# A change to a kernel

A Trainium2 kernel in Tile. Each change is traced through the code before it is run; then its result is given, and at the end why.

## The inputs

From the reference program:

~~~python
D_MODEL = 1024
BATCH = 1
SEQ = 1024
DEPTH = 2
CHUNK = 64
Q_BLOCK = 128
FOX_HEADS = 8
FOX_HEAD_DIM = 64
FOX_WIDTH = FOX_HEADS * FOX_HEAD_DIM
POOL_WINDOWS = (2, 4, 8, 16)
POOL_GROUPS = len(POOL_WINDOWS)
POOL_WIDTH = D_MODEL - FOX_WIDTH
POOL_GROUP_DIM = POOL_WIDTH // POOL_GROUPS
EVEN_IN_WIDTH = 3 * FOX_WIDTH + FOX_HEADS + POOL_WIDTH
LRU_WIDTH = D_MODEL
LRU_HEADS = 4
LRU_HEAD_DIM = LRU_WIDTH // LRU_HEADS
CONV_WIDTH = 4
LRU_C = 8.0
D_FF = -(-8 * D_MODEL // (3 * 256)) * 256
RMS_EPS = 1e-6
DEPTH_2 = 1
MLSTM_HEADS = 4
MLSTM_WIDTH = D_MODEL
MLSTM_HEAD_DIM = MLSTM_WIDTH // MLSTM_HEADS
MLSTM_CHUNK = 128
S5_WIDTH = D_MODEL // 2
S5_GROUP = 16
S5_GROUPS = S5_WIDTH // S5_GROUP
S5_STATE = 64
DT_MIN = 0.001
DT_MAX = 0.1
N_BRANCHES = 2
NORM_EPS = 1e-6
IN_TOTAL = 3 * MLSTM_WIDTH + 2 * MLSTM_HEADS + 2 * S5_WIDTH + N_BRANCHES * D_MODEL
_first_inputs = second_inputs
_narrow_inputs = second_inputs
_drawn_inputs = setup_inputs
def setup_inputs(seed=0):
    out = dict(first_inputs(seed))
    for name, value in second_inputs(seed + 1).items():
        if name != "x":
            out[name + "_2"] = value
    return out
def setup_inputs(seed=0):
    import zlib
    import numpy as np
    out = dict(_drawn_inputs(seed))
    spreads = {}
    factors = {'od_b_a': 22.238, 'od_b_x': 8.0, 'b_i_2': 3.681, 'b_glu_2': 2.885}
    for name, (base, spread) in spreads.items():
        noise = np.random.default_rng([zlib.crc32(name.encode()), seed]).standard_normal(out[name].shape)
        drawn = base * np.exp(spread * noise) if base else spread * noise
        out[name] = __import__('jax').numpy.asarray(drawn.astype(out[name].dtype))
    for name, factor in factors.items():
        out[name] = (out[name] * factor).astype(out[name].dtype)
    return out
~~~

## The kernel

This version passes the check below. Parts that the changes do not touch are left out, as marked.

~~~python
from contextlib import ExitStack
import numpy as np
import concourse.bass as bass
import concourse.tile as tile
from concourse import mybir
from concourse._compat import with_exitstack
from concourse.masks import make_identity
F32 = mybir.dt.float32
F32R = mybir.dt.float32r
BF16 = mybir.dt.bfloat16
AF = mybir.ActivationFunctionType
ALU = mybir.AluOpType
AX = mybir.AxisListType
PSUM = bass.MemoryType.PSUM
D = 1024
NT = 8
T = 512
NH = 2
FFT = 22
EPS = 1e-6
NEG = -1e30
GATE, UP, DOWN = 0, 22, 0
I32 = mybir.dt.int32
PI = 3.141592653589793
MAGIC = 12582912.0
# ... lines 26 to 36 stand in the diff
        self.dp = P("dram", space=bass.MemoryType.DRAM)
        c = self.cp
        self.ident = c.tile([128, 128], F32, name="ident")
        make_identity(nc, self.ident)
        self.ones2 = c.tile([128, 2], F32, name="ones2")
        nc.vector.memset(self.ones2, 1.0)
        self.pv = c.tile([128, io["pv"].shape[1]], F32, name="pvt")
        nc.sync.dma_start(self.pv, io["pv"])
# ... lines 45 to 66 stand in the diff
    def col(self, name, k, n=1):
        o = self.io["pvmap"][name] + k
        return self.pv[:, o:o + n]
    def _t(self, shape, dt, tag, bufs, name):
        return self.p.tile(list(shape), dt, tag=tag, bufs=bufs, name=name)
    def t4(self, name, shape=(128, 2, T), dt=F32R):
        return self._t(shape, dt, "t4", self.nslots, name)
    def t2(self, name, shape=(128, T), dt=F32, tag="t2", bufs=None):
        return self._t(shape, dt, tag, bufs or self.nt2, name)
    def small(self, name, shape, dt=F32, bufs=2):
        return self._t(shape, dt, name, bufs, name)
    def ps(self, name, shape=(128, T), dt=F32):
        return self.pp.tile(list(shape), dt, tag="ps", bufs=3, name=name)
    def pa(self, name, shape=(128, T), dt=F32):
        return self.pp.tile(list(shape), dt, tag="pa", bufs=3, name=name)
    def pn(self, name, shape=(128, T), dt=F32):
        return self.pp.tile(list(shape), dt, tag="pn", bufs=2, name=name)
# ... lines 84 to 95 stand in the diff
    def mm3(self, ps, sp, xs, ks=None, wk0=0):
        nc = self.nc
        n = len(xs)
        for k in range(n):
            h, l = sp[:, 0, wk0 + k], sp[:, 1, wk0 + k]
            nc.tensor.matmul(ps, h, xs[k][:, 0], start=k == 0, stop=False)
            nc.tensor.matmul(ps, h, xs[k][:, 1], start=False, stop=False)
            nc.tensor.matmul(ps, l, xs[k][:, 0], start=False, stop=k == n - 1)
    def split(self, src, name, scale=1.0, dst=None):
        nc = self.nc
        t = dst if dst is not None else self.t4(name)
        nc.scalar.activation(t[:, 0], src, AF.Copy, scale=scale)
        if scale == 1.0:
            nc.vector.tensor_tensor(t[:, 1], src, f(t[:, 0]), ALU.subtract)
        else:
            nc.vector.scalar_tensor_tensor(t[:, 1], src, scale, f(t[:, 0]), ALU.mult, ALU.subtract)
        return t
    def sumsq(self, xs):
        acc = None
        for x in xs:
            for i in range(2):
                acc = self.sumsq_step(acc, x[:, i])
        return acc
    def sumsq_step(self, acc, src):
        nc = self.nc
        q = self.t2("sq", tag="sq", bufs=2)
        nc.scalar.activation(q, src, AF.Square)
        if acc is not None:
            nc.vector.tensor_tensor(q, q, acc, ALU.add)
        return q
    def colsum(self, ss):
        pst = self.pn("sst")
# ... lines 128 to 138 stand in the diff
        nc.vector.reciprocal(r, s)
        t = self.small("nt", [128, 4])
        nc.vector.tensor_tensor(t, v, r, ALU.mult)
        nc.vector.tensor_tensor(t, t, r, ALU.mult)
        nc.vector.tensor_scalar(t, t, -0.5, 1.5, ALU.mult, ALU.add)
        nc.vector.tensor_tensor(r, r, t, ALU.mult)
        return r
    def bcast(self, r):
        pb = self.pn("rb")
        for b in range(4):
            self.nc.tensor.transpose(pb[:, 128 * b:128 * b + 128], r[:, b:b + 1].to_broadcast([128, 128]), self.ident)
        return pb
    def norm_steps(self, x, r, gname, gi, out):
        nc = self.nc
        pb = self.bcast(r)
        for k in range(NT):
            hf = self.t2("hf", tag="hf", bufs=2)
# ... lines 156 to 161 left out
    def norm_apply(self, x, r, gname, gi):
        out = []
        self.drain(self.norm_steps(x, r, gname, gi, out))
        return out
    def finish_steps(self, h, m, ss, gname, gi, stats=True):
# ... lines 167 to 169 left out
        rs = self.rstd(ss, 1.0 / D)
        yield
        pb = self.bcast(rs)
        x, s2 = self.x[h], None
        for k in range(NT):
# ... lines 175 to 178 left out
            if stats:
                s2 = self.sumsq_step(s2, xa)
# ... lines 181 to 186 left out
    def finished(self):
        self.drain(self.fin)
    def x_spill(self, h):
        self.store_x(self.xres[h], self.x[h])
        self.x[h] = None
    def x_back(self, h):
        self.x[h] = self.load_x(self.xres[h])
    def proj_out(self, w, xs):
        nc = self.nc
        m, ss = [], None
        for c in range(4):
            mt = self.t4("m", dt=F32)
            for i, sp in enumerate(self.wpair(w, c)):
                ps = self.ps("po")
                self.mm3(ps, sp, xs)
                nc.scalar.activation(mt[:, i], ps, AF.Copy)
                ss = self.sumsq_step(ss, mt[:, i])
            m.append(mt)
        return m, ss
    def ffn(self, xs, l, hook=None, groups=(6, 6, 4, 6)):
        nc, io = self.nc, self.io
        m = [self.t4("macc", dt=F32) for _ in range(4)]
        ss = None
        g0 = 0
        for gi, gn in enumerate(groups):
            hid = []
            for j in range(g0, g0 + gn, 2):
                for i in range(2):
                    pg = self.ps("pg")
                    self.mm3(pg, self.wtile(io["wg"][l, j + i]), xs)
                    th = self.t2("th")
# ... lines 218 to 224 left out
            nb = self.start(hook()) if hook and gi == len(groups) - 1 else None
            for c in range(4):
                for i, sp in enumerate(self.wpair(io["wd"][l], c, slice(g0, g0 + gn))):
                    pd = self.ps("pd")
# ... lines 229 to 237 left out
            if nb:
                self.drain(nb)
# ... lines 240 to 248 left out
    def store_x(self, dst, x):
        for k in range(4):
            self.nc.sync.dma_start(dst[256 * k:256 * k + 256].rearrange("(i p) t -> p i t", p=128), x[k])
# ... lines 252 to 255 left out
        nc.scalar.activation(e, e, AF.Exp, scale=-1.0)
# ... lines 257 to 272 left out
        sp = self.log1p_exp(lam, [128, NT])
# ... lines 274 to 286 left out
    def conv4(self, ps, wname, bname, k, halo, first, last, name):
        nc = self.nc
        w = lambda i: self.col(wname, i * NT + k)
        y = self.t2(name)
        nc.scalar.activation(y, ps, AF.Identity, scale=w(3), bias=self.col(bname, k))
        for i in range(3):
            s = 3 - i
            nc.vector.scalar_tensor_tensor(y[:, s:], ps[:, :T - s], w(i), y[:, s:], ALU.mult, ALU.add)
            if not first:
                nc.vector.scalar_tensor_tensor(y[:, :s], halo[:, i:], w(i), y[:, :s], ALU.mult, ALU.add)
        if not last:
            nc.vector.tensor_copy(halo, ps[:, T - 3:])
        return y
    def gelu2(self, ps, name, shape=(128, T)):
# ... lines 301 to 305 left out
        nc.scalar.activation(t, t, AF.Tanh, scale=0.7978845608028654)
# ... lines 307 to 310 left out
        for i, sp in enumerate(self.wpair(self.io["od_in"], 4 + hd)):
# ... lines 312 to 320 left out
        for sp in self.wpair(self.io["od_in"], hd):
# ... lines 322 to 348 left out
        nc.scalar.activation(e, e, AF.Sqrt, scale=0.25)
# ... lines 350 to 386 left out
    def xs_store(self, xs, h):
        for k in range(NT):
            self.nc.sync.dma_start(self.xsd[h][:, k], f(xs[k]))
    def xs_load(self, h):
        out = []
        for k in range(NT):
            t = self.t4("xs")
            self.nc.sync.dma_start(f(t), self.xsd[h][:, k])
            out.append(t)
        return out
    def wcols(self, src, name, nk=8, n=8):
        nc = self.nc
        raw = self.small(name + "r", [128, nk, n])
        nc.sync.dma_start(raw, src)
        sp = self.small(name, [128, 2, nk, n], F32R)
# ... lines 402 to 411 left out
        sp = self.wcols(w, "w8")
        pf = self.pn("pf")
# ... lines 414 to 416 left out
        pt = self.pn("pft")
# ... lines 418 to 425 left out
        lf = self.log_sigmoid(x, [128, 32])
        pc = self.pn("pc")
        for b in range(4):
            nc.tensor.transpose(pc[:8, 128 * b:128 * b + 128], lf[:, 8 * b:8 * b + 8], self.ident)
        cs = self.t2("cs")
# ... lines 431 to 438 left out
        nc, io = self.nc, self.io
        c0 = h * T
        ps = self.ps("pk")
# ... lines 442 to 454 left out
        ps = self.ps("pq")
# ... lines 456 to 466 left out
        ps = self.ps("pv")
        self.mm3(ps, self.wtile(io["ev_in"][8 + g]), xs)
        vf = self.t2("vf")
        nc.scalar.activation(vf, ps, AF.Copy)
        pt = self.pa("pvt")
# ... lines 472 to 474 left out
        pt = pt.rearrange("p (a d) -> p a d", d=64)
# ... lines 476 to 479 left out
    def attn(self, Q, KV, h, out):
# ... lines 481 to 503 left out
        of = self.t2("of")
        pd = self.pn("pden")
        for e in range(2):
            po = self.pn("pout")
            acc = None
            for j in range(n):
# ... lines 510 to 521 left out
                P = self.t4("P")[:, :, :w]
# ... lines 523 to 538 left out
            ac = self.split(acc, "acc")
# ... lines 540 to 552 left out
    def pool(self, xs, h, out):
        nc, io = self.nc, self.io
        pw = self.wtile(io["ev_pw"])
        for c in range(2):
            for i, sp in enumerate(self.wpair(io["ev_in"], 6 + c)):
# ... lines 558 to 570 left out
                s, lo = u, 0
                k = 1
                while k < w:
                    s2 = self.t4("us", [128, T + 16], F32)
# ... lines 575 to 587 left out
                pf = self.t2("pf")
                nc.scalar.activation(pf, pp, AF.Copy, scale=self.col("ev_pool_scale", g))
                out.append(self.split(pf, "pout"))
    def even(self, xs, h):
# ... lines 592 to 594 left out
        for g in range(4):
            for _ in self.attn_proj(xs, g, h):
                self.tick(self.TA)
            self.drain()
# ... lines 599 to 603 left out
            for hh in range(h):
                t = [self.t4("kl"), self.t4("kl"), self.t4("vl", [128, 8, 2, 64])]
                for i in range(3):
                    nc.sync.dma_start(f(t[i]).rearrange("p a b -> p (a b)") if i < 2 else f(t[i]).rearrange("p a l d -> p (a l d)"), self.kvd[hh][g][i])
                KV.append((t[:2], t[2]))
            KV.append((K, v))
# ... lines 610 to 612 left out
        self.drain()
        return out + pool
    TA = 8
    def setup_b2(self):
        nc, c = self.nc, self.cp
        self.hskip = c.tile([128, NT], F32, name="hskip")
        self.hhg = c.tile([128, NT], F32, name="hhg")
        self.hbglu = c.tile([128, 4], F32, name="hbglu")
        for t, n, w in ((self.hskip, "skip_a_2", 8), (self.hhg, "head_g_2", 8), (self.hbglu, "b_glu_2", 4)):
# ... lines 622 to 634 stand in the diff
        self.s5k = [d([128, 2, 128], F32, name=f"s5k{g}") for g in range(16)]
        self.s5r = [d([128, 2, 256], F32, name=f"s5r{g}") for g in range(16)]
        self.ubd = [d([128, 2, 4, 256], F32, name=f"ubd{k}") for k in range(4)]
        self.yd = [d([128, 4, 256], F32, name=f"yd{k}") for k in range(4)]
        self.oad = [d([128, NT, 2, T], F32, name=f"oad{h}") for h in range(NH)]
        self.xres = [d([D, T], F32, name=f"xres{h}") for h in range(NH)]
        self.rho4 = c.tile([128, 16], F32, name="rho4")
    def exp_acc(self, x):
        nc = self.nc
        S = [128, 16]
        k, r, p = (self.small("sx" + s, S) for s in "krp")
        nc.vector.tensor_scalar(k, x, 1.4426950408889634, -150.0, ALU.mult, ALU.max)
        nc.vector.tensor_scalar(k, k, 130.0, MAGIC, ALU.min, ALU.add)
        nc.vector.tensor_scalar(k, k, MAGIC, None, ALU.subtract)
# ... lines 649 to 656 left out
        ki = self.small("sxi", S, I32)
# ... lines 658 to 669 left out
    def s5_tables(self):
        nc, io = self.nc, self.io
        S = [128, 16]
        V, G = nc.vector, nc.gpsimd
# ... lines 674 to 691 left out
        t0, t1 = sm("t0"), sm("t1")
# ... lines 693 to 702 left out
        cs, sn = sm("cs"), sm("sn")
        nc.scalar.activation(sn, ang, AF.Sin)
        V.scalar_tensor_tensor(t1, ang, -1.0, ang, ALU.mult, ALU.max)
        nc.scalar.activation(cs, t1, AF.Sin, scale=-1.0, bias=self.halfpi)
# ... lines 707 to 732 left out
        qr, qi, den, nr = sm("qr"), sm("qi"), sm("den"), sm("nr")
# ... lines 734 to 749 left out
        for g0 in range(0, 16, GT):
# ... lines 751 to 768 left out
            for gi in range(GT):
# ... lines 770 to 779 left out
                pt = self.pn("s5pt", [128, 2, 128])
# ... lines 781 to 790 left out
                kf = self.t2("s5kf", [128, 128])
# ... lines 792 to 800 left out
        for g0 in range(0, 16, 2):
# ... lines 802 to 805 left out
            for k in range(8):
# ... lines 807 to 813 left out
                G.tensor_tensor(tm[0], R[:, :, 0, s], ei, ALU.mult)
                G.tensor_tensor(tm[1], R[:, :, 1, s], er, ALU.mult)
                G.tensor_tensor(R[:, :, 1, d], tm[0], tm[1], ALU.add)
                if k % 2:
                    yield
            for i in range(2):
                nc.sync.dma_start(self.s5r[g0 + i], R[:, i])
            yield
    def s5_in(self, xs, h):
        nc, io = self.nc, self.io
        for c in range(2):
            for i, sp in enumerate(self.wpair(io["w2_in"], 12 + c)):
                ps = self.ps("pub")
                self.mm3(ps, sp, xs)
                v = ps.rearrange("p (b j) -> p j b", j=4)
                u = self.t4("ub", [128, 2, 4, 128])
# ... lines 830 to 835 stand in the diff
        for gt in range(16):
            k, q = gt // 4, 32 * (gt % 4)
            UW = self.t4("s5UW", [128, 2, 512])
# ... lines 839 to 843 left out
            RM = self.t4("s5RM", [128, 2, 2, 256], F32)
            R, m3 = RM[:, 0], RM[:, 1]
            nc.sync.dma_start(R, self.s5r[gt])
            yield
            px = self.pn("s5px", [128, 2, 256])
# ... lines 849 to 877 left out
            yield
            py = self.pn("s5py", [128, 256])
            mm = nc.tensor.matmul
            mm(py, K[:, 0], U[:, 0], start=True, stop=False)
            mm(py, K[:, 0], U[:, 1], start=False, stop=False)
            mm(py, K[:, 1], U[:, 0], start=False, stop=False)
            for c in range(2):
                mm(py, O[:, c, 0], s[:, c, 0], start=False, stop=False)
                mm(py, O[:, c, 0], s[:, c, 1], start=False, stop=False)
                mm(py, O[:, c, 1], s[:, c, 0], start=False, stop=c == 1)
# ... lines 888 to 890 left out
            yield
    def mgates(self, xs, h):
# ... lines 893 to 1006 stand in the diff
            sb = slice(t0, t0 + 128)
            px = self.pa("mpx")[:, :w]
            for e in range(2):
                mm(px, ks[e][:, 0, sb], qs[e][:, 0, t0:], start=e == 0, stop=False)
# ... lines 1011 to 1105 stand in the diff
        yn, ys = [], []
        for k in range(4):
            t = self.t2("y5", [128, 4, 128])
            nc.sync.dma_start(t, self.yd[k][:, :, 128 * h:128 * h + 128])
            y = self.t2("y5n")
            G.tensor_scalar(y.rearrange("p (b i) -> p i b", i=4), t, 1.0, 0.0, ALU.mult, ALU.add)
            yn.append(y)
            ys.append(self.split(y, "y5s", 0.5))
        yb = []
        for c in range(2):
            wz = self.wpair(io["w2_in"], 14 + c)
            wg = self.wpair(io["w2_glu"], c)
            for i in range(2):
                k = 2 * c + i
                ps = self.ps("pzb")
                self.mm3(ps, wz[i], xs)
                z = self.t2("zb")
                nc.scalar.activation(z, ps, AF.Tanh, scale=0.5)
                V.scalar_tensor_tensor(z, z, 1.0, ps, ALU.add, ALU.mult)
                pg = self.ps("pgl")
                self.mm3(pg, wg[i], ys)
                t = self.t2("glu")
                nc.scalar.activation(t, pg, AF.Tanh, scale=0.5, bias=self.hbglu[:, k:k + 1])
# ... lines 1129 to 1134 stand in the diff
            pr = []
            for i in range(2):
                ps = self.ps("pg1")
                self.mm3(ps, w1[i], xs)
                t = self.t2("g1")
                nc.scalar.activation(t, ps, AF.Tanh, scale=0.5)
                pa = self.ps("pya")
# ... lines 1142 to 1147 stand in the diff
                self.mm3(ps, w2[i], xs)
                t = self.t2("g2")
                nc.scalar.activation(t, ps, AF.Tanh, scale=0.5)
                pb = self.ps("pyb")
                self.mm3(pb, wb[i], yb)
# ... lines 1153 to 1186 stand in the diff
        self.x, self.r = [None, None], [None, None]
        def load(h):
            self.x[h] = self.load_x(io["x"][:, h * T:h * T + T])
        def norm(h, gname, gi, out):
            return self.norm_steps(self.x[h], self.r[h], gname, gi, out)
        def first(h):
            load(h)
            t = self.x[h]
            return self.norm_apply(t, self.rstd(self.sumsq(t), 1.0 / D), "mix_pre_g", 0)
        xs[0] = first(0)
        for h in range(NH):
# ... lines 1198 to 1200 left out
            else:
                self.finished()
                xs[0] = self.norm_apply(self.x[0], self.r[0], "ffn_pre_g", 0)
            m, ss = self.proj_out(io["ev_out"], y)
            load(h)
            self.finish(h, m, ss, "mix_post_g", 0)
        def ffn(l, h, g, groups=(6, 6, 4, 6)):
# ... lines 1208 to 1211 left out
            m, ss = self.ffn(xs[h], l, hook, groups)
# ... lines 1213 to 1216 left out
        bg = self.start(self.s5_tables())
# ... lines 1218 to 1221 left out
        self.drain(bg)
        y, st = [[], []], {}
        for h in range(NH):
            for hd in range(4):
# ... lines 1226 to 1228 left out
                if h == 0 and hd == 1:
                    self.finished()
                    xs[1] = []
                    nb = self.start(norm(1, "mix_pre_g", 1, xs[1]))
                self.odd_rec(h, hd, st, y[h])
            if h == 0:
                self.drain(nb)
                self.x_spill(1)
                st = {}
                self.odd_conv(xs[1], 1, 0, st)
                self.odd_gate(xs[1], 0, st)
            else:
                self.finished()
                xs[0] = self.norm_apply(self.x[0], self.r[0], "ffn_pre_g", 1)
                self.x_spill(0)
            m, ss = self.proj_out(io["od_out"], y[h])
            self.x_back(h)
            self.finish(h, m, ss, "mix_post_g", 1)
        ffn(1, 0, ("ffn_pre_g", 1))
# ... lines 1248 to 1261 stand in the diff
    net.setup_l0()
    net.setup_l1()
    net.setup_b2()
# ... lines 1265 to 1268 left out
def _pack(vecs):
    cols, m, o = [], {}, 0
    for name, v in vecs:
        a = np.asarray(v).reshape(-1, 128).T
        cols.append(a); m[name] = o; o += a.shape[1]
    return np.ascontiguousarray(np.concatenate(cols, 1)), m
def _layout(i):
# ... lines 1276 to 1278 left out
    V = [(n, a[n]) for n in ("mix_pre_g", "mix_post_g", "ffn_pre_g", "ffn_post_g", "ev_pool_scale", "od_conv_w", "od_conv_b", "od_b_a", "od_b_x", "od_lam",
         "norm_pre_g_2", "conv_w_2", "conv_b_2", "head_g_2", "skip_a_2", "b_glu_2", "norm_post_g_2")]
# ... lines 1281 to 1289 left out
    st = np.stack
# ... lines 1291 to 1302 left out
def kernel(**inputs):
# ... lines 1304 to 1308 left out
    arrays, io = {}, {"pvmap": pvmap}
    for name, a in lay.items():
        arrays[f"in_{name}_dram"] = a
        io[name] = nc.dram_tensor(f"in_{name}_dram", a.shape, mybir.dt.from_np(a.dtype), kind="ExternalInput").ap()
# ... lines 1313 to 1317 left out
~~~

## The check

Each version is built for the chip and then run in the instruction-level simulator with its race detector on. The run must end, and the outputs must be finite and agree with the reference within bounds. A version can fail by a data race, a semaphore race, a deadlock, NaN or inf, wrong values, a read of memory that it has not written, or a refusal by the build. The simulator fills memory that was never written with NaN and refuses most reads of bytes that still belong to an earlier tile. Tile gives a tile its slot at its first write; tiles of one tag take their slots in the order in which the code first writes them, while other ready work may be reordered; a deadlock over slots is found when the kernel is built.

## Change 1, to the kernel above

~~~diff
--- before.py
+++ after.py
@@ -26,11 +26,11 @@
 def f(ap):
     return ap.bitcast(F32)
 class Model:
-    def __init__(self, ctx, tc, io, slots=29, nraw=3, nwsp=4, nt2=14):
+    def __init__(self, ctx, tc, io, slots=28, nwsp=5, nt2=18):
         self.tc, self.nc, self.io = tc, tc.nc, io
         nc = self.nc
         P = lambda name, bufs=1, **k: ctx.enter_context(tc.tile_pool(name=name, bufs=bufs, **k))
-        self.nslots, self.nraw, self.nwsp, self.nt2 = slots, nraw, nwsp, nt2
+        self.nslots, self.nwsp, self.nt2 = slots, nwsp, nt2
         self.cp = P("const")
         self.p = P("work")
         self.pp = P("psum", space=PSUM)
@@ -45,22 +45,23 @@
         self.setup()
     bg = ()
     def tick(self, n=1):
-        for g in list(self.bg):
-            for _ in range(n):
-                if next(g, StopIteration) is StopIteration:
-                    self.bg.remove(g)
+        for e in list(self.bg):
+            e[2] += n * e[1]
+            while e[2] >= 1:
+                e[2] -= 1
+                if next(e[0], self) is self:
+                    self.bg.remove(e)
                     break
     def drain(self, g=None):
         if g is None:
             while self.bg:
                 self.tick()
-        else:
-            for _ in g:
-                pass
-            if g in self.bg:
-                self.bg.remove(g)
-    def start(self, g):
-        self.bg = list(self.bg) + [g]
+            return
+        for _ in g:
+            pass
+        self.bg = [e for e in self.bg if e[0] is not g]
+    def start(self, g, rate=1):
+        self.bg = list(self.bg) + [[g, rate, 0]]
         return g
     def setup(self):
         pass
@@ -84,12 +85,11 @@
     def wtile(self, src):
         nc = self.nc
         nk = src.shape[1]
-        raw = self.p.tile([128, 8, 128], F32, tag="raw", bufs=self.nraw, name="raw")
-        nc.sync.dma_start(raw[:, :nk], src)
         sp = self.p.tile([128, 2, 8, 128], F32R, tag="wsp", bufs=self.nwsp, name="wsp")
-        s = raw[:, :nk]
-        nc.gpsimd.tensor_scalar(sp[:, 0, :nk], s, 1.0, 0.0, ALU.mult, ALU.add)
-        nc.vector.tensor_tensor(sp[:, 1, :nk], s, f(sp[:, 0, :nk]), ALU.subtract)
+        lo = f(sp[:, 1, :nk])
+        nc.sync.dma_start(lo, src)
+        nc.gpsimd.tensor_scalar(sp[:, 0, :nk], lo, 1.0, 0.0, ALU.mult, ALU.add)
+        nc.vector.tensor_tensor(sp[:, 1, :nk], lo, f(sp[:, 0, :nk]), ALU.subtract)
         return sp
     def wpair(self, arr, c, ks=slice(None)):
         return [self.wtile(arr[2 * c + i][:, ks]) for i in range(2)]
@@ -128,11 +128,14 @@
         for b in range(4):
             self.nc.tensor.matmul(pst[:, 2 * b:2 * b + 2], ss[:, 128 * b:128 * b + 128], self.ones2, start=True, stop=True)
         return pst
-    def rstd(self, ss, inv_n, eps=EPS):
+    def rstd(self, ss, inv_n, eps=None):
         nc = self.nc
         pst = self.colsum(ss)
         v = self.small("nv", [128, 4])
-        nc.vector.tensor_scalar(v, pst[:, 0:8:2], inv_n, eps, ALU.mult, ALU.add)
+        if eps is None:
+            nc.vector.tensor_scalar(v, pst[:, 0:8:2], inv_n, EPS, ALU.mult, ALU.add)
+        else:
+            nc.vector.scalar_tensor_tensor(v, pst[:, 0:8:2], inv_n, eps, ALU.mult, ALU.add)
         s = self.small("nsq", [128, 4])
         nc.scalar.activation(s, v, AF.Sqrt)
         r = self.small("nr", [128, 4], bufs=4)
@@ -622,13 +625,11 @@
             nc.vector.tensor_scalar(t, self.col(n, 0, w), 0.5, None, ALU.mult)
         self.c_halo = c.tile([128, NT, 3], F32, name="c_halo")
         self.m_carry = c.tile([4, 1], F32, name="m_carry")
-        self.ncol = c.tile([128, 4, 2, 2], F32R, name="ncol")
-        self.ones_r = c.tile([128, 128], F32R, name="ones_r")
-        nc.vector.memset(f(self.ones_r), 1.0)
+        self.ncol = c.tile([128, 4, 2, 2], F32, name="ncol")
         self.halfpi = c.tile([128, 1], F32, name="halfpi")
         nc.vector.memset(self.halfpi, PI / 2)
         d = self.dp.tile
-        self.mrow = [d([4, 3, T], F32, name=f"mrow{h}") for h in range(NH)]
+        self.mrow = [d([4, 2, T], F32, name=f"mrow{h}") for h in range(NH)]
         self.cst = [d([128, 2, 2, 256], F32, name=f"cst{i}") for i in range(4)]
         self.s5w = [d([128, 2, 2, 128], F32, name=f"s5w{g}") for g in range(16)]
         self.s5o = [d([128, 2, 2, 128], F32, name=f"s5o{g}") for g in range(16)]
@@ -830,6 +831,7 @@
                 nc.scalar.activation(u[:, 0], v, AF.Copy)
                 nc.vector.tensor_tensor(u[:, 1], v, f(u[:, 0]), ALU.subtract)
                 nc.sync.dma_start(self.ubd[2 * c + i][:, :, :, 128 * h:128 * h + 128], f(u))
+                self.tick(3)
     def s5_main(self):
         nc = self.nc
         V, G = nc.vector, nc.gpsimd
@@ -893,114 +895,166 @@
         nc = self.nc
         V = nc.vector
         x = self.rows8(xs, self.io["w2_if"], self.col("b_if_2", 0)[:8])
+        yield
         x3 = x.rearrange("p (b e) -> p b e", e=8)
         lf = self.log_sigmoid(x3[:, :, 4:8], [128, 4, 4])
         ig = self.small("mig", [128, 4, 4])
         V.tensor_copy(ig, x3[:, :, 0:4])
-        pf, pi = self.pn("mpf"), self.pn("mpi")
+        yield
+        pf = self.pn("mpf")
         for b in range(4):
-            s = slice(128 * b, 128 * b + 128)
-            nc.tensor.transpose(pf[:4, s], lf[:, b], self.ident)
-            nc.tensor.transpose(pi[:4, s], ig[:, b], self.ident)
+            nc.tensor.transpose(pf[:4, 128 * b:128 * b + 128], lf[:, b], self.ident)
         cb = self.t2("mcb")
         V.tensor_tensor_scan(cb[:4], self.ones2[:4, :1].to_broadcast([4, T]), pf[:4], 0.0, ALU.mult, ALU.add)
+        yield
+        pi = self.pn("mpi")
+        for b in range(4):
+            nc.tensor.transpose(pi[:4, 128 * b:128 * b + 128], ig[:, b], self.ident)
         A = self.t2("mA")
         V.tensor_tensor(A[:4], pi[:4], cb[:4], ALU.subtract)
+        M = self.t2("mM")
+        V.tensor_tensor_scan(M[:4], A[:4], A[:4], -3.0e38 if h == 0 else self.m_carry, ALU.max, ALU.max)
+        nm = self.t2("mnm")
+        V.scalar_tensor_tensor(nm[:4], cb[:4], -1.0, M[:4], ALU.mult, ALU.subtract)
+        yield
         pa = self.pn("mpa")
         for b in range(4):
-            nc.tensor.transpose(pa[:, 4 * b:4 * b + 4], A[:4, 128 * b:128 * b + 128], self.ident[:4, :4])
+            for i, t in enumerate((A, nm)):
+                nc.tensor.transpose(pa[:, 16 * i + 4 * b:16 * i + 4 * b + 4], t[:4, 128 * b:128 * b + 128], self.ident[:4, :4])
+        pa = pa[:, :32].rearrange("p (i b e) -> p i b e", i=2, e=4)
         ac = self.small("macol", [128, 4, 4])
-        V.tensor_copy(ac, pa[:, :16].rearrange("p (b e) -> p b e", e=4))
-        M = self.t2("mM")
-        V.tensor_tensor_scan(M[:4], A[:4], A[:4], -3.0e38 if h == 0 else self.m_carry, ALU.max, ALU.max)
+        V.tensor_copy(ac, pa[:, 0])
+        em = self.small("mem", [128, 4, 4])
+        nc.scalar.activation(em, pa[:, 1], AF.Exp)
         rows = self.t4("mrows", [4, 2, T], F32)
         V.tensor_scalar(rows[:, 0], M[:4], -1.0, None, ALU.mult)
-        V.scalar_tensor_tensor(rows[:, 1], cb[:4], -1.0, M[:4], ALU.mult, ALU.subtract)
         if h:
-            V.tensor_scalar(A[:4], M[:4], -1.0, self.m_carry, ALU.mult, ALU.add)
-            nc.sync.dma_start(self.mrow[h][:, 2], A[:4])
+            V.tensor_scalar(rows[:, 1], M[:4], -1.0, self.m_carry, ALU.mult, ALU.add)
         else:
+            V.tensor_copy(rows[:, 1], rows[:, 0])
             V.tensor_tensor(self.m_carry, cb[:4, T - 1:], M[:4, T - 1:], ALU.add)
-        nc.sync.dma_start(self.mrow[h][:, :2], rows)
-        return ac
-    def mhead(self, xs, ac, hd, h):
+        nc.sync.dma_start(self.mrow[h], rows)
+        self.mg = (ac, em)
+    def mconv(self, xs, h, hd):
+        nc = self.nc
+        c2, cs, us = [], [], []
+        for i, sp in enumerate(self.wpair(self.io["w2_in"], hd)):
+            k = 2 * hd + i
+            ps = self.ps("mpu")
+            self.mm3(ps, sp, xs)
+            us.append(self.split(ps, "mus"))
+            y = self.conv4(ps, "conv_w_2", "conv_b_2", k, self.c_halo[:, k], h == 0, h == NH - 1, "mc")
+            th = self.t2("mth")
+            nc.scalar.activation(th, y, AF.Tanh, scale=0.5)
+            nc.vector.scalar_tensor_tensor(y, th, 1.0, y, ALU.add, ALU.mult)
+            c2.append(y)
+            cs.append(self.split(y, "mcs", 0.5))
+            self.tick()
+        return dict(c2=c2, cs=cs, us=us)
+    def mout(self, xs, hd, st):
+        st["o"] = []
+        for sp in self.wpair(self.io["w2_in"], 8 + hd):
+            ps = self.ps("mpo")
+            self.mm3(ps, sp, xs)
+            th = self.t2("mto")
+            self.nc.scalar.activation(th, ps, AF.Tanh, scale=0.5)
+            st["o"].append(th)
+            self.tick()
+    def mz(self, xs, hd, st):
+        st["z"] = []
+        for sp in self.wpair(self.io["w2_in"], 4 + hd):
+            ps = self.ps("mpz")
+            self.mm3(ps, sp, xs)
+            th = self.t2("mtz")
+            self.nc.scalar.activation(th, ps, AF.Tanh, scale=0.5)
+            self.nc.vector.scalar_tensor_tensor(th, th, 1.0, ps, ALU.add, ALU.mult)
+            st["z"].append(th)
+            self.tick()
+    def mattn(self, h, hd, st):
         nc, io = self.nc, self.io
-        V, G = nc.vector, nc.gpsimd
-        rb = self.t4("mrb", [128, 2, T], F32)
-        nc.sync.dma_start(rb, self.mrow[h][hd:hd + 1, 0:2].to_broadcast([128, 2, T]))
+        V, G, mm = nc.vector, nc.gpsimd, nc.tensor.matmul
+        ac, em = self.mg
+        c2, cs, us = st["c2"], st["cs"], st["us"]
+        rb = self.t2("mrb")
+        nc.sync.dma_start(rb, self.mrow[h][hd:hd + 1, 0].to_broadcast([128, T]))
+        wqkv = self.wpair(io["w2_qkv"], hd)
         if h:
             it = self.t2("mit")
-            nc.sync.dma_start(it, self.mrow[h][hd, 2:3].to_broadcast([128, T]))
+            nc.sync.dma_start(it, self.mrow[h][hd:hd + 1, 1].to_broadcast([128, T]))
             nc.scalar.activation(it, it, AF.Exp)
             C = self.t4("mC", [128, 2, 2, 256])
             nc.sync.dma_start(f(C), self.cst[hd])
-        c2, cs, us = [], [], []
-        for i, sp in enumerate(self.wpair(io["w2_in"], hd)):
-            k = 2 * hd + i
-            ps = self.ps("mpu")
-            self.mm3(ps, sp, xs)
-            y = self.conv4(ps, "conv_w_2", "conv_b_2", k, self.c_halo[:, k], h == 0, h == NH - 1, "mc")
-            us.append(self.split(ps, "mus"))
-            th = self.t2("mth")
-            nc.scalar.activation(th, y, AF.Tanh, scale=0.5)
-            V.scalar_tensor_tensor(y, th, 1.0, y, ALU.add, ALU.mult)
-            c2.append(y)
-            cs.append(self.split(y, "mcs", 0.5))
-            self.tick()
-        wqkv = self.wpair(io["w2_qkv"], hd)
-        qs, qi, ks = [], [], []
-        kf, vf = [], []
+        yield
+        qs, qi, ks, qf, kf, vf = [], [], [], [], [], []
         for i in range(2):
-            ps = self.ps("mpq")
+            ps = self.pa("mpq")
             self.mm3(ps, wqkv[i], cs, wk0=0)
             qs.append(self.split(ps, "mqs"))
             if h:
-                qf = self.t2("mqf")
-                V.tensor_tensor(qf, ps, it, ALU.mult)
-                qi.append(self.split(qf, "mqi"))
+                qf.append(self.t2("mqf"))
+                V.tensor_tensor(qf[i], ps, it, ALU.mult)
+                qi.append(self.split(qf[i], "mqi"))
+            yield
         for i in range(2):
-            ps = self.ps("mpk")
+            ps = self.pa("mpk")
             self.mm3(ps, wqkv[i], cs, wk0=2)
             ks.append(self.split(ps, "mks", 0.0625))
             if not h:
-                t = self.t2("mkf")
-                nc.scalar.activation(t, ps, AF.Copy, scale=0.0625)
-                kf.append(t)
+                kf.append(self.t2("mkf"))
+                nc.scalar.activation(kf[i], ps, AF.Copy, scale=0.0625)
+            yield
+        for i in range(2):
+            ps = self.pa("mpv")
+            self.mm3(ps, wqkv[i], us, wk0=4)
+            vf.append(self.t2("mvf"))
+            nc.scalar.activation(vf[i], ps, AF.Copy)
+            yield
+        def turned(src, p, name):
+            pt = self.pa(name, [128, 2, 256])
+            for b in range(2):
+                for i in range(2):
+                    s = 256 * p + 128 * b
+                    nc.tensor.transpose(pt[:, b, 128 * i:128 * i + 128], src[i][:, s:s + 128], self.ident)
+            return pt
+        vs, kw, kacc = [], [], None
         if not h:
-            kw, kacc = self.mkeys(hd, kf, ac, rb)
-        self.tick()
-        for i in range(2):
-            ps = self.ps("mpv")
-            self.mm3(ps, wqkv[i], us, wk0=4)
-            t = self.t2("mvf")
-            nc.scalar.activation(t, ps, AF.Copy)
-            vf.append(t)
-        vs = []
-        for b in range(4):
-            pt = self.pa("mpt", [128, 256])
-            for i in range(2):
-                nc.tensor.transpose(pt[:, 128 * i:128 * i + 128], vf[i][:, 128 * b:128 * b + 128], self.ident)
-            v = self.t2("mv", [128, 2, 256], F32R)
-            vs.append(self.split(pt, "mv", dst=v))
+            ws = self.small("mws", [128, 4])
+            nc.scalar.activation(ws, ac[:, :, hd], AF.Exp, bias=rb[:, T - 1:])
+            for p in range(2):
+                pt = turned(kf, p, "mkt")
+                t = self.t2("mkw", [128, 2, 256])
+                for b in range(2):
+                    nc.scalar.activation(t[:, b], pt[:, b], AF.Copy, scale=ws[:, 2 * p + b:2 * p + b + 1])
+                kw.append(self.split(t, "mkws", dst=self.t4("mkws", [128, 2, 2, 256])))
+                if p:
+                    G.tensor_tensor(kacc, kacc, t, ALU.add)
+                else:
+                    kacc = t
+                yield
+        for p in range(2):
+            pt = turned(vf, p, "mvt")
+            vs.append(self.split(pt, "mv", dst=self.t4("mv", [128, 2, 2, 256])))
+            yield
         if not h:
-            self.mstate(hd, kw, kacc, vs)
-        self.tick()
-        pd = self.pn("mpd")
-        pnum = [self.ps("mpn") for _ in range(2)]
-        mm = nc.tensor.matmul
-        if h:
-            for d in range(2):
-                s = slice(128 * d, 128 * d + 128)
-                for e in range(2):
-                    mm(pnum[d], C[:, e, 0, s], qi[e][:, 0], start=e == 0, stop=False)
-                    mm(pnum[d], C[:, e, 0, s], qi[e][:, 1], start=False, stop=False)
-                    mm(pnum[d], C[:, e, 1, s], qi[e][:, 0], start=False, stop=False)
-            nb = lambda e, l: self.ncol[:, hd, e, l:l + 1].to_broadcast([128, 128])
+            C = self.t4("mCw", [128, 2, 2, 256])
             for e in range(2):
-                mm(pd, nb(e, 0), qi[e][:, 0], start=e == 0, stop=False)
-                mm(pd, nb(e, 0), qi[e][:, 1], start=False, stop=False)
-                mm(pd, nb(e, 1), qi[e][:, 0], start=False, stop=False)
-        acc = None
+                s = slice(128 * e, 128 * e + 128)
+                pc = self.pa("mpc", [128, 256])
+                for b in range(4):
+                    k, v = kw[b // 2][:, :, b % 2, s], vs[b // 2][:, :, b % 2]
+                    mm(pc, k[:, 0], v[:, 0], start=b == 0, stop=False)
+                    mm(pc, k[:, 0], v[:, 1], start=False, stop=False)
+                    mm(pc, k[:, 1], v[:, 0], start=False, stop=b == 3)
+                self.split(pc, "mC", dst=C[:, e])
+                yield
+            pn = self.pn("mpnn", [128, 2, 2])
+            for e in range(2):
+                for b in range(2):
+                    mm(pn[:, e], kacc[:, b, 128 * e:128 * e + 128], self.ones2, start=b == 0, stop=b == 1)
+            V.tensor_copy(self.ncol[:, hd], pn)
+            nc.sync.dma_start(self.cst[hd], f(C))
+            yield
+        S, acc = [], None
         for j in range(4):
             t0 = 128 * j
             w = T - t0
@@ -1011,95 +1065,64 @@
                 mm(px, ks[e][:, 0, sb], qs[e][:, 1, t0:], start=False, stop=False)
                 mm(px, ks[e][:, 1, sb], qs[e][:, 0, t0:], start=False, stop=e == 1)
             dm = self.t2("mdm")[:, :w]
-            nc.scalar.activation(dm, rb[:, 0, t0:], AF.Exp, bias=ac[:, j, hd:hd + 1])
+            nc.scalar.activation(dm, rb[:, t0:], AF.Exp, bias=ac[:, j, hd:hd + 1])
             G.affine_select(dm[:, :128], dm[:, :128], pattern=[[1, 128]], compare_op=ALU.is_ge, fill=0.0, base=0, channel_multiplier=-1)
             V.tensor_tensor(dm, px, dm, ALU.mult)
-            S = self.t4("mS")[:, :, :w]
-            nc.scalar.activation(S[:, 0], dm, AF.Copy)
-            V.tensor_tensor(S[:, 1], dm, f(S[:, 0]), ALU.subtract)
-            for d in range(2):
-                s = slice(128 * d, 128 * d + 128)
-                st = j == 0 and not h
-                mm(pnum[d][:, t0:], vs[j][:, 0, s], S[:, 0], start=st, stop=False)
-                mm(pnum[d][:, t0:], vs[j][:, 0, s], S[:, 1], start=False, stop=False)
-                mm(pnum[d][:, t0:], vs[j][:, 1, s], S[:, 0], start=False, stop=j == 3)
+            if j < 3:
+                s2 = self.t4("mS")
+            st2 = s2[:, :, :w] if j < 3 else s2[:, :, 256:384]
+            nc.scalar.activation(st2[:, 0], dm, AF.Copy)
+            V.tensor_tensor(st2[:, 1], dm, f(st2[:, 0]), ALU.subtract)
+            S.append(st2)
             if acc is None:
                 acc = dm
             else:
                 G.tensor_tensor(acc[:, t0:], acc[:, t0:], dm, ALU.add)
-            self.tick()
-        ap = self.split(acc, "macc")
-        mm(pd, self.ones_r, ap[:, 0], start=not h, stop=False)
-        mm(pd, self.ones_r, ap[:, 1], start=False, stop=True)
-        rc = self.t2("mrc")
-        nc.scalar.activation(rc, pd, AF.Abs)
-        nc.scalar.activation(rb[:, 1], rb[:, 1], AF.Exp)
-        V.tensor_tensor(rc, rc, rb[:, 1], ALU.max)
-        V.reciprocal(rc, rc)
-        hn = []
+            yield
+        hn, ss = [], None
+        for d in range(2):
+            s = slice(128 * d, 128 * d + 128)
+            po = self.pa("mpn")
+            if h:
+                for e in range(2):
+                    mm(po, C[:, e, 0, s], qi[e][:, 0], start=e == 0, stop=False)
+                    mm(po, C[:, e, 0, s], qi[e][:, 1], start=False, stop=False)
+                    mm(po, C[:, e, 1, s], qi[e][:, 0], start=False, stop=False)
+            for j in range(4):
+                v = vs[j // 2][:, :, j % 2, s]
+                o = po[:, 128 * j:]
+                mm(o, v[:, 0], S[j][:, 0], start=j == 0 and not h, stop=False)
+                mm(o, v[:, 0], S[j][:, 1], start=False, stop=False)
+                mm(o, v[:, 1], S[j][:, 0], start=False, stop=j == 3)
+            t = self.t2("mh")
+            V.scalar_tensor_tensor(t, st["o"][d], 1.0, po, ALU.add, ALU.mult)
+            hn.append(t)
+            ss = self.sumsq_step(ss, t)
+            yield
+        pd = self.pn("mpd", [128, 4, 2])
+        for b in range(4):
+            s = slice(128 * b, 128 * b + 128)
+            mm(pd[:, b], acc[:, s], self.ones2, start=True, stop=not h)
+            if h:
+                for e in range(2):
+                    mm(pd[:, b], qf[e][:, s], self.ncol[:, hd, e], start=False, stop=e == 1)
+        w = self.small("mw", [128, 4])
+        nc.scalar.activation(w, pd[:, :, 0], AF.Abs)
+        V.tensor_tensor(w, w, em[:, :, hd], ALU.max)
+        V.tensor_tensor(w, w, w, ALU.mult)
+        V.tensor_scalar(w, w, EPS, 1e-36, ALU.mult, ALU.max)
+        yield
+        yield
+        rs = self.rstd(ss, 0.25 / 256, w)
+        yield
+        pb = self.bcast(rs)
         for i in range(2):
-            t = self.t2("mh")
-            V.tensor_tensor(t, pnum[i], rc, ALU.mult)
-            hn.append(t)
-        ss = None
-        for i, sp in enumerate(self.wpair(io["w2_in"], 8 + hd)):
-            ps = self.ps("mpo")
-            self.mm3(ps, sp, xs)
-            th = self.t2("mto")
-            nc.scalar.activation(th, ps, AF.Tanh, scale=0.5)
-            V.scalar_tensor_tensor(hn[i], th, 1.0, hn[i], ALU.add, ALU.mult)
-            ss = self.sumsq_step(ss, hn[i])
-            self.tick()
-        pb = self.bcast(self.rstd(ss, 0.25 / 256))
-        out = []
-        for i, sp in enumerate(self.wpair(io["w2_in"], 4 + hd)):
             k = 2 * hd + i
             V.scalar_tensor_tensor(hn[i], hn[i], self.hhg[:, k:k + 1], pb, ALU.mult, ALU.mult)
             V.scalar_tensor_tensor(hn[i], c2[i], self.hskip[:, k:k + 1], hn[i], ALU.mult, ALU.add)
-            ps = self.ps("mpz")
-            self.mm3(ps, sp, xs)
-            th = self.t2("mtz")
-            nc.scalar.activation(th, ps, AF.Tanh, scale=0.5)
-            V.scalar_tensor_tensor(th, th, 1.0, ps, ALU.add, ALU.mult)
-            V.tensor_tensor(th, th, hn[i], ALU.mult)
-            out.append(self.split(th, "moa", 0.5))
-            self.tick()
-        return out
-    def mkeys(self, hd, kf, ac, rb):
-        nc = self.nc
-        G = nc.gpsimd
-        ws = self.small("mws", [128, 4])
-        nc.scalar.activation(ws, ac[:, :, hd], AF.Exp, bias=rb[:, 0, T - 1:])
-        kw, acc = [], None
-        for b in range(4):
-            pt = self.pa("mkt", [128, 256])
-            for i in range(2):
-                nc.tensor.transpose(pt[:, 128 * i:128 * i + 128], kf[i][:, 128 * b:128 * b + 128], self.ident)
-            t = self.t2("mkw", [128, 256])
-            nc.scalar.activation(t, pt, AF.Copy, scale=ws[:, b:b + 1])
-            kw.append(self.split(t, "mkws", dst=self.t2("mkws", [128, 2, 256], F32R)))
-            if acc is None:
-                acc = t
-            else:
-                G.tensor_tensor(acc, acc, t, ALU.add)
-        return kw, acc
-    def mstate(self, hd, kw, acc, vs):
-        nc = self.nc
-        V = nc.vector
-        C = self.t4("mCw", [128, 2, 2, 256])
-        for e in range(2):
-            s = slice(128 * e, 128 * e + 128)
-            pc = self.pa("mpc", [128, 256])
-            for b in range(4):
-                nc.tensor.matmul(pc, kw[b][:, 0, s], vs[b][:, 0], start=b == 0, stop=False)
-                nc.tensor.matmul(pc, kw[b][:, 0, s], vs[b][:, 1], start=False, stop=False)
-                nc.tensor.matmul(pc, kw[b][:, 1, s], vs[b][:, 0], start=False, stop=b == 3)
-            self.split(pc, "mC", dst=C[:, e])
-            pn = self.pn("mpnn", [128, 2])
-            nc.tensor.matmul(pn, acc[:, s], self.ones2, start=True, stop=True)
-            nc.scalar.activation(self.ncol[:, hd, e, 0:1], pn[:, :1], AF.Copy)
-            V.tensor_tensor(self.ncol[:, hd, e, 1:2], pn[:, :1], f(self.ncol[:, hd, e, 0:1]), ALU.subtract)
-        nc.sync.dma_start(self.cst[hd], f(C))
+            V.tensor_tensor(hn[i], st["z"][i], hn[i], ALU.mult)
+            nc.sync.dma_start(self.oad[h][:, k], f(self.split(hn[i], "moa", 0.5)))
+            yield
     def merge(self, xs, oa, h):
         nc, io = self.nc, self.io
         V, G = nc.vector, nc.gpsimd
@@ -1129,6 +1152,7 @@
                 V.scalar_tensor_tensor(t, t, 1.0, yn[k], ALU.add, ALU.mult)
                 V.tensor_tensor(t, t, z, ALU.mult)
                 yb.append(self.split(t, "yb", 0.125))
+                self.tick()
         out = []
         for c in range(4):
             w1, wa = self.wpair(io["w2_in"], 16 + c), self.wpair(io["w2_ao"], c)
@@ -1142,6 +1166,7 @@
                 self.mm3(pa, wa[i], oa)
                 V.scalar_tensor_tensor(t, t, 1.0, pa, ALU.add, ALU.mult)
                 pr.append(t)
+                self.tick()
             w2, wb = self.wpair(io["w2_in"], 20 + c), self.wpair(io["w2_bo"], c)
             for i in range(2):
                 ps = self.ps("pg2")
@@ -1153,34 +1178,58 @@
                 V.scalar_tensor_tensor(t, t, 1.0, pb, ALU.add, ALU.mult)
                 V.tensor_tensor(t, t, pr[i], ALU.add)
                 out.append(self.split(t, "mrg", 0.5))
+                self.tick()
         return out
-    def block2(self, xs_fn, dst):
+    def block2(self, xsA, norm, dst):
         io = self.io
-        xs = [None, None]
+        xs = [xsA, []]
+        self.s5_in(xs[0], 0)
+        self.xs_store(xs[0], 0)
+        st = self.mconv(xs[0], 0, 0)
+        g = self.start(self.mgates(xs[0], 0))
+        self.mout(xs[0], 0, st)
+        self.finished()
+        nb = self.start(norm(xs[1]), 4)
+        self.mz(xs[0], 0, st)
+        self.drain(nb)
+        self.x_spill(1)
+        self.s5_in(xs[1], 1)
+        self.xs_store(xs[1], 1)
+        self.drain(g)
+        self.start(self.s5_main(), 1.5)
         for h in range(NH):
-            xs[h] = xs_fn(h)
-            self.s5_in(xs[h], h)
-            if h:
-                self.xs_store(xs[h], h)
-        self.start(self.s5_main())
-        for h in range(NH):
-            if h:
-                xs[h] = self.xs_load(h)
-            ac = self.mgates(xs[h], h)
             for hd in range(4):
-                for i, t in enumerate(self.mhead(xs[h], ac, hd, h)):
-                    self.nc.sync.dma_start(self.oad[h][:, 2 * hd + i], f(t))
+                self.start(self.mattn(h, hd, st), 3)
+                new = None
+                if "o" not in st:
+                    self.mout(xs[h], hd, st)
+                if hd < 3:
+                    new = self.mconv(xs[h], h, hd + 1)
+                if "z" not in st:
+                    self.mz(xs[h], hd, st)
+                if hd == 3 and h == 0:
+                    xs[1] = self.xs_load(1)
+                    g = self.start(self.mgates(xs[1], 1))
+                    new = self.mconv(xs[1], 1, 0)
+                    self.drain(g)
+                st = new
+        self.drain()
+        for h in (1, 0):
+            if h == 0:
+                xs[0] = self.xs_load(0)
             oa = []
             for k in range(NT):
-                self.drain() if k == 0 else None
                 oa.append(self.t4("oa"))
                 self.nc.sync.dma_start(f(oa[k]), self.oad[h][:, k])
             mg = self.merge(xs[h], oa, h)
+            if h == 0:
+                self.finished()
+                self.store_x(dst[:, T:], self.x[1])
             m, ss = self.proj_out(io["w2_o"], mg)
             self.x_back(h)
             self.finish(h, m, ss, "norm_post_g_2", 0, stats=False)
-            self.finished()
-            self.store_x(dst[:, h * T:h * T + T], self.x[h])
+        self.finished()
+        self.store_x(dst[:, :T], self.x[0])
     def run(self, out):
         io = self.io
         xs = [None, None]
@@ -1248,14 +1297,7 @@
         self.x_spill(1)
         ffn(1, 1, ("norm_pre_g_2", 0))
         self.x_spill(0)
-        def second(h):
-            if h == 0:
-                return xs[0]
-            self.finished()
-            xs[1] = self.norm_apply(self.x[1], self.r[1], "norm_pre_g_2", 0)
-            self.x_spill(1)
-            return xs[1]
-        self.block2(second, out)
+        self.block2(xs[0], lambda o: norm(1, "norm_pre_g_2", 0, o), out)
 @with_exitstack
 def tile_model(ctx: ExitStack, tc: tile.TileContext, io, out):
     net = Model(ctx, tc, io)
~~~

### Trace

1. The hunks, in diff order.
- `__init__`: `slots` 29→28, `raw` tag removed, `nwsp` 4→5, `nt2` 14→18.
- `tick`/`drain`/`start`: background entries become `[g, rate, credit]`.
- `wtile`: the DMA lands in `sp[:, 1]` through an F32 view.
- `rstd`: optional tensor `eps`.
- `setup_b2`: `ncol` F32, `ones_r` gone, `mrow` [4,2,T].
- `s5_in`: `tick(3)`.
- `mgates` becomes a generator. `mhead` splits into `mconv`, `mout`, `mz` and generator `mattn` (tags t2, t4, wsp, ps, pa, pn, sq and small ones).
- `merge`: ticks.
- `block2`: new order, h=1 merged before h=0.
- `run`: passes `norm` as a lambda.

2. Space. A `raw` slot is 8·128·4 = 4096 B, so three free 12288 B. `wsp` adds 8192, `t4` frees 4096, and `t2` adds 4·2048 = 8192, for a sum of 0. `ones_r` frees 512 B. `mem` and `mw` add two small slots each, at most 256 B when padded. `mkw` [128,2,256] is 2048 B, and `mv`/`mkws` [128,2,2,256] are 4096 B, equal to their slots. Growth is not positive.

3. `tick`. With rate 1.5 the credits run 1.5 (one step), 2.0 (two steps), and so on. `next(e[0], self) is self` marks the end; `remove` then `break` follows. `drain(g)` runs g out and filters by identity. The first `self.start` makes `bg` a list, so `remove` never meets the tuple.

4. `wtile`. The DMA writes `lo`, GpSimd reads `lo` and writes half 0, and VectorE reads `lo` and half 0 and writes `sp[:, 1]`, exactly the bytes of `lo`. Each element is read before its own write, and `tensor_tensor` has no 2-port mode, as the Trainium skill's VectorE page states. All are SBUF operands. Tile sees one tile, so the RAW and WAR edges are drawn.

5. `wsp` lifetimes. `mattn` holds `wqkv` (2) over steps 1 to 7; the foreground pair holds 2. At hd=1 head 0 stands at step 6 with 2, plus `mout`'s 2. In the first tick head 0 passes step 7 before head 1 takes its pair. The peak is 4; `merge` holds `wz`+`wg` = 4 of 5.

6. `mgates`. `pf` and `pi` are each consumed before the next yield. `pa` columns are 16i+4b..+4: 0..15 and 16..31, all written before the two reads. `rows[:, 1]` is written in both branches, so the whole `mrow` DMA reads written bytes. `m_carry` is written at h=0 and read at h=1, after `drain(g)`. `self.mg` is fetched at `mattn`'s first step. Head (0,3) takes its first step in `mout`'s tick, before `mgates(xs[1],1)` replaces `mg`.

7. PSUM flags. `pd[:, b]` opens with start=True per b, clearing the bank's bits. Group b−1 is already complete and its data stay, as the Trainium skill's PSUM page states. `pn[:, e]` is likewise sequential. `po` starts once: at h=0 with j=0 over all 512 columns, at h=1 with e=0 of C. j=1 then uses 128.. with width 384, and j=3 uses 384.. with width 128. `S[3]` is `s2[:, :, 256:384]` beside `S[2]` at 0..255, so they are disjoint.

8. Values. `pd` gives the denominator d per query on partitions, matching `em`'s [token, block, head]. w = EPS·max(|d|, em)² joins mean(h²), equal to normalising h/d. The factor 0.25/256 accounts for `1 + tanh`. `kacc` sums two p, then two b in PSUM, covering four blocks. `kw[b//2][:, :, b%2, s]` indexes hi/lo, then block. `qf` times `ncol` in F32 replaces the split. The floor 1e-36 keeps the square root positive. In `rstd` only `pst` is a PSUM input.

9. Could the `sq` tag (2 slots) lock? `ss` is held over steps 19–23 at h=0. Neighbouring heads 0 and 1 differ by 6 steps: after hd=0, head 0 is at 6; after hd=1, 24 and 18. Head 1's step 19 comes after head 0's `rstd` at 23. Later heads differ by 18, and (0,3) leads (1,0) by 18. In `merge` `sq` is unused, and `finished()` precedes `proj_out`.

10. `pn` (2 slots). `pb` is held after step 24 over a tick edge. Head 1 is then in S steps, which use `pa` only, so `s5_main` has the other slot. Whether its hidden lines hold `px` over a yield is not shown; even then, head 0's `pb` makes two.

11. t2 (18) in hd=1, third tick. Head 0 after step 15: c2 2, o 2, z 2, rb, acc = 8. Head 1 after step 7: c2 2, o 2, rb, kf 2, vf 2 = 9. The next head's y adds 1, making 18. Head 1's `mkw` is a nineteenth. Does that lock? Step 9's transposes read `kf` into another `pa` slot and need no t2 slot, so they can run ahead and free both `kf`. It closes by allowed reordering.

12. t4 (28) in hd=1. xs 8, head 0 `qs ks kw vs C` = 9, head 1 at step 6 `us qs ks` = 6, the next head's split 2: 25. `s5_main` shows `UW` and `RM`; its other tiles are left out. This is tight, not shown to exceed.

13. t4 in the h=0 `merge`. xs 8, oa 8, ys 4, and the pending finish holds m 4 and x[1] 4: 28. The first `yb` makes 29 in code order. The finish chain comes later in code but its printed part takes `pn` and small slots only. It can run ahead and free m: 24 + 4 yb = 28. The later peak xs 8 + oa 8 + yb 4 + mrg 6 = 26 needs x[1] gone. `store_x(dst[:, T:], self.x[1])` stands after `merge` but needs only the finish, so it can also go early. The hidden finish lines decide whether a t4 is needed there.

14. DRAM order. `ubd` is complete for both h before `s5_main` starts. `yd` and `oad` are read after `drain()`. `cst` is written at h=0 and read at h=1, through tracked tiles. `norm(xs[1])` is evaluated after `finished()`, so `x[1]` and `r[1]` are set.

15. Weighing. Arithmetic, flags, operands and written bytes close. The riskiest new access is the slot taken by the first `yb` in the h=0 merge, closed by the finish chain and the early `store_x`. A build deadlock over t4 or t2 is the remaining danger. The forecast is a pass.

Verdict before the run: it passes the check (chance of passing: 69 in 100).

### Result

The version deadlocked.

~~~text
DeadlockException: Deadlock detected!
Tile mvt_19343 (needed by I-19344, InstMatmult from kernel.py::1017) is waiting for a slot of tag 'pa' of pool 'psum' (bufs=3); all of that tag's slots are held by mpx_19299, mpx_19314, mpx_19329.
Tile mth_19265 (needed by I-19266, InstActivation from kernel.py::948) is waiting for a slot of tag 't2' of pool 'work' (bufs=18); all of that tag's slots are held by mc_18203, mc_18259, mc_18721, mc_18799, mc_19138, mc_19259, mdm_19190, mkw_19213, mrb_18741, mrb_18958, mto_18304, mto_18370, mto_18902, mto_19013, mtz_18429, mtz_18489, mvf_19100, mvf_19204.
Tile mpo_19762 (needed by I-19763, InstMatmult from kernel.py::101) is waiting for a slot of tag 'ps' of pool 'psum' (bufs=3); all of that tag's slots are held by mpo_19645, mpz_19383, mpz_19506.
Tile wsp_20078 (needed by I-20079, InstDMACopy from kernel.py::90) is waiting for a slot of tag 'wsp' (without tag= or offset=, a tile's tag is its name) of pool 'work' (bufs=5); all of that tag's slots are held by wsp_19641, wsp_19734, wsp_19738, wsp_19875, wsp_19879.
If the tiles on a line above must be live at the same time, raise bufs= for their tag or give some of them another tag.
  line 1356, in kernel: with tile.TileContext(nc) as tc:
~~~

## Trying a fix

All 18 `t2` slots are held: six `mc`, four `mto`, two `mtz`, two `mrb`, two `mvf`, one `mkw`, one `mdm`. `mth_19265`, in head 2's second `mconv` half, waits. Head 1's `mvf` pair is freed by `mvt_19343`, which waits for `pa`; `mpx_19299`, `mpx_19314` and `mpx_19329` hold `pa` until head 0's next `mdm`, which comes after `mth` in `t2` order. `ps` and `wsp` queue behind. In code order hd=1 peaks at 19. `self.start(self.mattn(h, hd, st), 3)` sets this off: hd=0 has two ticks, so head 0 enters hd=1 at step 6, while later heads enter the next turn at 18. Head 0 must reach 18 as well. A faster first rate supplies that without the SBUF space that more slots would take.

~~~diff
--- before.py
+++ after.py
@@ -1200,5 +1200,5 @@
         for h in range(NH):
             for hd in range(4):
-                self.start(self.mattn(h, hd, st), 3)
+                self.start(self.mattn(h, hd, st), 9 if h == hd == 0 else 3)
                 new = None
                 if "o" not in st:
~~~

Head 0 takes steps 1 to 9 and 10 to 18 in hd=0, with a printed `t2` peak of 13, and ends in hd=1's first tick. Later turns peak near 16, below 18. `wsp` stays at 4 and `sq` at 2. The remaining risk is `t4`: at h=1 the printed tiles reach 24 of 28 beside the partly left-out tiles of `s5_main`, and the h=0 merge is full. A pass is somewhat likelier than not. Chance of passing: 62 in 100.

The patched version was refused by the build.

~~~text
DOES NOT COMPILE: [INTERNAL_ERROR] [NCC_INLA001] Unhandled exception with message: === BIR verification failed ===
Reason: Instruction output is consumed by FP32r matmult I-441 but is not rounded to FP32r
Instruction: I-438
Opcode: DMACopy
Instruction Source: (DMACopy: I-438)Source Kernel "kernel:"File "kernel.py",line 90
Output index: 0
Argument AP:
Access Pattern: [[2048,128],[1,1024]]
Offset: 1024
Memory Location: {wsp_437}@SB<0,184608>(128x8192)#Internal DebugInfo: <wsp_437||[128, 2, 8, 128]>
[cut]
~~~

### A second try, on top of the first

The run shows that the slot deadlock is gone and that another fault it hid now stands. Change 1's `wtile` sends the weight DMA (line 90, `I-438`) into `wsp_437` at offset 1024, the `sp[:, 1]` half, and the build objects that matmul `I-441` consumes this output as FP32r though this DMA, through an F32 view, does not round. The later `tensor_tensor` overwrites the same bytes, but the verifier does not accept that as clearing the DMA's write; the message is cut after the location. The raw weights therefore need an F32 tile that no matmul reads. A `raw` tag with two slots costs 8192 B, which taking `wsp` from five slots to four pays; step 5's count of four holds. Other printed DMAs into F32R tiles restore data that `split` rounded, or, for `kl` and `vl`, data stored from other F32R tiles.

~~~diff
--- before.py
+++ after.py
@@ -86,7 +86,8 @@
         nc = self.nc
         nk = src.shape[1]
-        sp = self.p.tile([128, 2, 8, 128], F32R, tag="wsp", bufs=self.nwsp, name="wsp")
-        lo = f(sp[:, 1, :nk])
+        raw = self.p.tile([128, 8, 128], F32, tag="raw", bufs=2, name="raw")
+        lo = raw[:, :nk]
         nc.sync.dma_start(lo, src)
+        sp = self.p.tile([128, 2, 8, 128], F32R, tag="wsp", bufs=self.nwsp - 1, name="wsp")
         nc.gpsimd.tensor_scalar(sp[:, 0, :nk], lo, 1.0, 0.0, ALU.mult, ALU.add)
         nc.vector.tensor_tensor(sp[:, 1, :nk], lo, f(sp[:, 0, :nk]), ALU.subtract)
~~~

Both halves of `wsp` are now written only by GpSimd and VectorE through F32R outputs, as in the version that passed, so the refusal should go. Against that version the tags sum to zero: `raw` minus 4096, `t4` minus 4096, `t2` plus 8192 bytes. `wsp` has no spare slot: `wqkv` and one foreground pair fill all four, as do the four tiles in `merge`. Each `raw` slot frees after its two reads. The slot count and the unseen numeric run remain the risks. Chance of passing: 77 in 100.

The patched version passed the check.

The run confirms both mends together: `raw` meets the rounding rule and the faster first head clears the slots; the patched version was not run on a chip. It cures both faults for the check, giving up the removal of the `raw` tag, the fifth `wsp` slot and most of head 0's overlap with head 1. "Head 0 must reach 18" is false: by the printed tick order a rate of 6 leaves it at 12 and runs steps 13 to 18 in hd=1's first tick, before head 2's `mth` is requested; that rate was not run. The `mvf` pair also needs both of head 1's `mvt` tiles before it is free, not `mvt_19343` alone. "`split` rounded" is a guess for `xs`: those lines are left out.

## Why change 1 failed

First writes of one tag keep code order, as the check states, so a blocked tile also blocks every later tile of its tag, and a release in another tag can wait on it. Before the change each `mhead` ran in one piece, with no second head's tiles between its own.

The second rule is the build's: no DMA from a kernel input may write through an F32 view into a tile that an FP32r matmul reads, later overwritten or not. The F32 tile `raw` kept to it.

On a chip. The build stops while the instructions are being ordered, so no program exists and nothing reaches a chip.

The trace in hindsight. Step 11 went wrong. It made `mkw` the nineteenth tile, showed that `kf` can be freed, and ended "It closes by allowed reordering". It never counted the next requests: the following `y` and `mth`, after `kf` is gone and while `kacc` stays.

The release was also not followed across tags. `vf` leaves through `pa` at head 1's steps 10 and 11, and the same tick puts head 0's steps 16 to 18 ahead of it in a tag of `bufs=3`. The printed tick order shows both.

Step 15 named a deadlock over `t2` as a remaining danger, but called the `t4` slot in `merge` the riskiest access; the patched version passed with `merge` unchanged. Its "operands" did not close for `wtile`, so a deadlock was not the only danger left.

Step 4 checked the order and the bytes of `wtile`, and both hold. It did not ask what kind of instruction writes a tile that an F32R matmul reads, which the build refuses on its own account.

To carry over. When generators are interleaved over shared slot tags, count the holders at every tile request in the tick order, and follow each hoped-for release through its other tags. A release is no help if it queues behind tiles that themselves wait, in code order, behind the blocked request. When a staging tile is merged into an operand tile, check the build's rules on who may write the operand, as well as the order of the accesses.
